# A change to a kernel

A Trainium2 kernel in raw Bass. Each change is traced through the code before it is run; then its result is given, and at the end why.

## The inputs

From the reference program:

~~~python
D_MODEL = 1024
BATCH = 1
SEQ = 1024
DEPTH = 1
RWKV_HEADS = 8
RWKV_HEAD_DIM = 64
RWKV_DIM = RWKV_HEADS * RWKV_HEAD_DIM
DECAY_LORA = 64
ICLR_LORA = 64
GATE_LORA = 128
RWKV_GN_EPS = 64e-5
FOX_HEADS = 8
FOX_HEAD_DIM = 64
FOX_DIM = FOX_HEADS * FOX_HEAD_DIM
Q_BLOCK = 128
SSM_HEADS = 16
SSM_HEAD_DIM = 64
SSM_DIM = SSM_HEADS * SSM_HEAD_DIM
SSM_GROUPS = 2
SSM_STATE = 128
CONV_WIDTH = 4
SSD_CHUNK = 128
SSM_CONV_DIM = SSM_DIM + 2 * SSM_GROUPS * SSM_STATE
NORM_EPS = 1e-5
N_BRANCHES = 3
RWKV_COLS = 3 * RWKV_DIM + DECAY_LORA + ICLR_LORA + GATE_LORA
FOX_COLS = 3 * FOX_DIM + FOX_HEADS
SSM_COLS = SSM_DIM + SSM_CONV_DIM + SSM_HEADS
GATE_COLS = N_BRANCHES * D_MODEL
OFF_FOX = RWKV_COLS
OFF_SSM = OFF_FOX + FOX_COLS
OFF_GATE = OFF_SSM + SSM_COLS
IN_COLS = OFF_GATE + GATE_COLS
N_EXPERTS = 32
N_EXPERT_GROUPS = 4
EXPERTS_PER_GROUP = N_EXPERTS // N_EXPERT_GROUPS
TOP_K = 2
D_EXPERT = 512
DISPATCH_BLOCK = 128
DEEPNORM_ALPHA = (2 * DEPTH) ** 0.25
~~~

The reference program's inputs, by name, type and shape:

~~~text
x: float32 [1, 1024, 1024]
w_in: float32 [1, 1024, 8984]
rwkv_mu: float32 [1, 1792]
rwkv_w0: float32 [1, 512]
rwkv_w_up: float32 [1, 64, 512]
rwkv_a0: float32 [1, 512]
rwkv_a_up: float32 [1, 64, 512]
rwkv_g_up: float32 [1, 128, 512]
rwkv_k_k: float32 [1, 512]
rwkv_k_a: float32 [1, 512]
rwkv_r_k: float32 [1, 512]
rwkv_gn_g: float32 [1, 512]
rwkv_gn_b: float32 [1, 512]
fox_f_bias: float32 [1, 8]
ssm_conv_w: float32 [1, 4, 1536]
ssm_conv_b: float32 [1, 1536]
ssm_dt_bias: float32 [1, 16]
ssm_a_log: float32 [1, 16]
ssm_d: float32 [1, 16]
ssm_norm_g: float32 [1, 1024]
gate_bias: float32 [1, 3, 1024]
w_br_rwkv: float32 [1, 512, 1024]
w_br_fox: float32 [1, 512, 1024]
w_br_ssm: float32 [1, 1024, 1024]
w_out: float32 [1, 1024, 1024]
ln1_g: float32 [1, 1024]
ln1_b: float32 [1, 1024]
router_w: float32 [1024, 32]
router_bias: float32 [32]
exp_w_gate: float32 [1, 32, 1024, 512]
exp_w_up: float32 [1, 32, 1024, 512]
exp_w_down: float32 [1, 32, 512, 1024]
ln2_g: float32 [1, 1024]
ln2_b: float32 [1, 1024]
~~~

## The kernel

This version passes the check below. Parts that the changes do not touch are left out, as marked.

~~~python
from contextlib import ExitStack
import numpy as np
import concourse.bass as bass
from concourse import mybir
F32 = mybir.dt.float32
F32R = mybir.dt.float32r
BF16 = mybir.dt.bfloat16
I32 = mybir.dt.int32
U32 = mybir.dt.uint32
ALU = mybir.AluOpType
ACT = mybir.ActivationFunctionType
AX = mybir.AxisListType
P = 128
# ... lines 14 to 16 left out
NT = T // P
HALF = 512
RH, HD = 8, 64
RT = RH * HD // P
FH = 8
SH, SG, SN = 16, 2, 128
ST = SH * HD // P
# ... lines 24 to 26 left out
DE = 512
FF = DE // P
# ... lines 29 to 40 left out
GATES_IN_SI = [3 * KD - 2, 3 * KD - 1]
GATES_IN_RI, GATES_IN_RC, GATE_IN_FA, GATE_IN_RO = [KD + 5, KD + 6], [KD + 7], KD + 4, KD + 3
# ... lines 43 to 99 left out
    def sb(self, name, shape, dt=F32):
        return self.ctx.enter_context(self.nc.sbuf_tensor(f"{self.stage}_sb_{name}", shape, dt))
# ... lines 102 to 130 left out
def split(eng, high, low, full, rounded, count, done, stood):
# ... lines 132 to 134 left out
    eng.tensor_tensor(low, full, high, ALU.subtract).then_inc(done, 1)
class SplitWeights:
# ... lines 137 to 150 left out
    def cut(self, pool, t, b):
        pool.wait_ge(self.used, t + 1)
        pool.wait_ge(self.loaded, t * 16 + 16)
        split(pool, self.high[b][:, :, :], self.low[b][:, :, :], self.full[:, :, :], self.rounded, t + 1, self.ready,
              self.stood)
# ... lines 156 to 158 left out
class HalvedWeights:
# ... lines 160 to 175 left out
    def cut(self, pool, t, j):
        n = 2 * t + j
        if t >= 2:
            pool.wait_ge(self.used, t - 1)
        pool.wait_ge(self.loaded, n * 16 + 16)
        at = slice(j * self.HK, (j + 1) * self.HK)
        split(pool, self.high[t % 2][:, at, :], self.low[t % 2][:, at, :], self.full[:, :, :], self.rounded, n + 1, self.ready,
              self.stood)
# ... lines 184 to 186 left out
class UnitWeights:
# ... lines 188 to 202 left out
    def cut(self, pool, u, j):
        pool.wait_ge(self.used, u - 1)
        pool.wait_ge(self.loaded, u * 16 + 16)
        split(pool, self.high[j][:, :, :], self.low[j][:, :, :], self.full[:, :, :], self.rounded, u + 1, self.ready, self.stood)
# ... lines 207 to 261 left out
def rwkv_inputs(nc, k):
    with Space(nc, "ri") as s:
# ... lines 264 to 306 left out
        with s.block() as block:
# ... lines 308 to 524 left out
            def _(act):
# ... lines 526 to 544 left out
                def sigmoids(i):
# ... lines 546 to 548 left out
                    nc.scalar.activation(sg, flat(ps_x), ACT.Sigmoid, bias=col(k, "w0", i)).then_inc(sg_ready, 1)
# ... lines 550 to 552 left out
                    nc.scalar.activation(rate, flat(ps_t), ACT.Sigmoid, bias=col(k, "a0", i)).then_inc(rate_ready, 1)
# ... lines 554 to 564 left out
                for i in range(RT):
# ... lines 566 to 578 left out
                    nc.scalar.activation(e_pos, cc, ACT.Exp, scale=-KAPPA).then_inc(exps_ready, 1)
                    act.wait_ge(exps_ready, 4 * i + 1)
                    nc.scalar.activation(e_neg, cc, ACT.Exp, scale=KAPPA).then_inc(exps_ready, 1)
                    nc.scalar.activation(e_ex, cx, ACT.Exp, scale=-KAPPA).then_inc(exps_ready, 1)
                    nc.scalar.activation(k.decays[:, i, :], span[:, :], ACT.Exp, scale=-KAPPA).then_inc(exps_ready, 1)
# ... lines 584 to 588 left out
                    nc.scalar.activation(sq[:, :], sq[:, :], ACT.Exp, scale=-0.5).then_inc(norm_ready, 1)
# ... lines 590 to 623 left out
                def keep_ahead(n, ps, to):
                    act.wait_ge(projected, GATE_AT + n + 1)
                    nc.scalar.activation(to, flat(ps), ACT.Sigmoid, bias=col(k, "gate_bias", ahead[n])).then_inc(ahead_kept, 1)
# ... lines 627 to 710 left out
def rwkv_chunks(nc, k):
    with Space(nc, "rc") as s:
# ... lines 713 to 716 left out
        gate = k.room[:, KD + 1, :]
# ... lines 718 to 727 left out
        ps_p, ps_y = s.ps("p", [P, HALF]), s.ps("y", [P, HALF])
# ... lines 729 to 756 left out
        with s.block() as block:
# ... lines 758 to 789 left out
            def _(pe):
                mm = nc.tensor.matmul
# ... lines 792 to 911 left out
            def _(dve):
# ... lines 913 to 918 left out
                def step(front, back):
# ... lines 920 to 930 left out
                    if back is not None:
                        bc, bb = back[0], back[1]
                        dve.wait_ge(s_done, bc + 1)
                        tt(state[1 - bb][:, :, :], ps_p[:, 0:RT * HD].rearrange("p (t d) -> p t d", d=HD),
                           k.decays[:, :, bass.ds(bc, 1)].to_broadcast([P, RT, HD]), ALU.mult).then_inc(s_scaled, 1)
# ... lines 936 to 945 left out
            def _(act):
                copy = nc.scalar.copy
                def through(back, n):
# ... lines 949 to 953 left out
                    elif n == 1:
                        act.wait_ge(u_done, bc + 1)
                        copy(u[:, :, :].rearrange(flat), ps_y[:, :]).then_inc(u_copied, 1)
# ... lines 957 to 977 left out
                def keep_gate(c):
# ... lines 979 to 982 left out
                    nc.scalar.activation(gate, ps_g[:, :, :].rearrange("p a b -> p (a b)"), ACT.Sigmoid,
                                         bias=col(k, "gate_bias", g)).then_inc(gate_kept, 1)
                    act.wait_ge(gate_kept, c + 1)
                    act.dma_start(k.gates_d[bass.ds(g, 1)].rearrange("o p t -> (o p) t"), gate).then_inc(gate_out, 16)
# ... lines 987 to 1003 left out
def rwkv_merge(nc, k):
    with Space(nc, "ro") as s:
# ... lines 1006 to 1008 left out
        eps = s.sb("eps", [P, 1])
# ... lines 1010 to 1012 left out
        gate = [k.room[:, KD + b, :] for b in range(2)]
# ... lines 1014 to 1030 left out
        with s.block() as block:
            @block.sync
            def _(sp):
# ... lines 1034 to 1041 left out
                def gates(i):
                    if i >= 2:
                        sp.wait_ge(merged, i - 1)
                    sp.dma_start(gate[i % 2], k.gates_d[i]).then_inc(gate_loaded[i % 2], 16)
# ... lines 1046 to 1124 left out
            def _(act):
# ... lines 1126 to 1129 left out
                for i in range(RT):
# ... lines 1131 to 1142 left out
                    nc.scalar.activation(sd[i % 2][:, :], sd[i % 2][:, :], ACT.Exp, scale=-0.5).then_inc(sd_ready, 1)
# ... lines 1144 to 1153 left out
            def _(dve):
                nc.vector.memset(eps[:, :], RWKV_EPS).then_inc(eps_set, 1)
# ... lines 1156 to 1162 left out
                def remain(i):
                    dve.wait_ge(o_rounded, i + 1)
                    nc.vector.tensor_tensor(low_o[:, i, :], k.rwkv_oT[:, i, :], high_o[:, i, :], ALU.subtract).then_inc(o_ready, 1)
# ... lines 1166 to 1182 left out
                for i in range(KD):
# ... lines 1184 to 1187 left out
                    nc.vector.tensor_tensor(k.merged[:, i, :], gate[i % 2], flat(ps_m[i % 2]), ALU.mult).then_inc(merged, 1)
                dve.wait_ge(merged, KD)
DT_AT, SMALL = 32, 48
def fox_project(nc, k):
    with Space(nc, "fp") as s:
# ... lines 1193 to 1201 left out
        bias, a_exp = s.sb("bias", [SMALL, 1]), s.sb("a_exp", [SMALL, 1])
# ... lines 1203 to 1223 left out
        with s.block() as block:
            @block.sync
            def _(sp):
# ... lines 1227 to 1229 left out
                sp.dma_start(bias[fs, :], k.f_bias).then_inc(bias_in, 16)
                sp.dma_start(bias[ds, :], k.dt_bias).then_inc(bias_in, 16)
# ... lines 1232 to 1289 left out
            def _(act):
# ... lines 1291 to 1297 left out
                nc.scalar.activation(ln[:, :], ab[:, :], ACT.Exp).then_inc(log_done, 1)
                act.wait_ge(log_done, 1)
                nc.scalar.activation(ln[:, :], ln[:, :], ACT.Ln, bias=1.0).then_inc(log_done, 1)
                act.wait_ge(bias_in, 48)
                nc.scalar.activation(a_exp[ds, :], a_exp[ds, :], ACT.Exp).then_inc(a_ready, 1)
# ... lines 1303 to 1305 left out
                nc.scalar.activation(ln[ds, :], sums[ds, :], ACT.Exp).then_inc(grown, 1)
# ... lines 1307 to 1312 left out
                nc.scalar.activation(k.dec[:, :, :], k.dec[:, :, :], ACT.Exp).then_inc(dec_ready, 1)
                nc.scalar.activation(k.end[:, :, :], ps_end, ACT.Exp).then_inc(dec_ready, 1)
                act.wait_ge(dec_ready, 2)
            @block.gpsimd
            def _(pool):
# ... lines 1318 to 1320 left out
                for t in range(2, 2 * pairs):
                    w.cut(pool, t, t % 2)
# ... lines 1323 to 1326 left out
                w.cut(pool, 2 * pairs, 0)
                pool.wait_ge(w.ready, 2 * pairs + 2)
            @block.vector
            def _(dve):
# ... lines 1331 to 1333 left out
                v.memset(bias[:, :], 0.0).then_inc(cleared, 1)
                v.memset(a_exp[:, :], 0.0).then_inc(cleared, 1)
                v.tensor_copy(last_row[:, :], mat(k, "ident")[:, P - 1:P].to_broadcast([P, P])).then_inc(row_ready, 1)
                def keep_low(n):
                    dve.wait_ge(copied, n + 1)
                    dve.wait_ge(stored[n % 2], 32 * (n // 2) + 32)
                    v.scalar_tensor_tensor(qk_low[n % 2][:, :], ps[n % 2][:, :, :].rearrange("p a b -> p (a b)"),
                                           HD ** -0.5 if n < pairs else 1.0, qk_high[n % 2][:, :], ALU.mult, ALU.subtract
# ... lines 1342 to 1348 left out
                link(v.tensor_scalar(raw[:, :], ps_s[0:SMALL, :, :].rearrange("p a b -> p (a b)"), bias[:, :], None, ALU.add))
# ... lines 1350 to 1359 left out
                link(v.tensor_tensor(raw[fs, :], raw[fs, :], ln[fs, :], ALU.subtract))
# ... lines 1361 to 1364 left out
                v.tensor_tensor(c_low[:, :], sums[fs, :], c_high[:, :], ALU.subtract).then_inc(c_ready, 1)
# ... lines 1366 to 1369 left out
                for n, t in ((0, k.dt_tok), (1, k.cums_tok)):
                    v.tensor_copy(t[:, :, :], ps_tok[:, :, n * SH:(n + 1) * SH]).then_inc(tok_copied, 1)
                dve.wait_ge(tok_copied, 2)
                dve.wait_ge(end_done, 1)
                v.tensor_tensor(k.dec[:, :, :], ps_end, k.cums_tok[:, :, :], ALU.subtract).then_inc(dec_arg, 1)
                dve.wait_ge(dec_arg, 1)
def fox_attend(nc, k):
    with Space(nc, "fa") as s:
# ... lines 1378 to 1390 left out
        gate = w[:, :, :].rearrange("p a c -> p (a c)")
# ... lines 1392 to 1417 left out
        with s.block() as block:
# ... lines 1419 to 1437 left out
            def _(pe):
# ... lines 1439 to 1441 left out
                mm = nc.tensor.matmul
                pe.wait_ge(consts, 6)
                def score(h, b, n):
# ... lines 1445 to 1448 left out
                    for lo in range(0, end, HALF):
                        hi = min(lo + HALF, end)
                        mm(ps_s[n % 2][:, lo:hi], q_both[b][:, q:q + P], k_high[b][:, lo:hi], start=True, stop=False,
                           skip_group_check=True)
                        mm(ps_s[n % 2][:, lo:hi], q_high[b][:, q:q + P], k_low[b][:, lo:hi], start=False, stop=(hi < end),
                           skip_group_check=True)
                    mm(ps_s[n % 2][:, q:q + P], eye[:, :], far[:, :], start=False, stop=True,
# ... lines 1456 to 1468 left out
                def times_v(h, b, n):
# ... lines 1470 to 1476 left out
                    for j in range(i + 1):
                        for a in range(P // QW):
                            qs = slice(a * QW, (a + 1) * QW)
                            m = mm(ps_o[n % 2][qs, 0:HD], pt[n % 2][:, j, qs], v_now[b][:, j, :],
# ... lines 1481 to 1508 left out
            def _(act):
# ... lines 1510 to 1512 left out
                nc.scalar.activation(gate, ps_t[:, :, :].rearrange("p c t -> p (c t)"), ACT.Sigmoid,
                                     bias=col(k, "gate_bias", GATE_IN_FA)).then_inc(gate_kept, 1)
                act.wait_ge(gate_kept, 1)
                act.dma_start(k.gates_d[GATE_IN_FA], gate).then_inc(gate_out, 16)
# ... lines 1517 to 1521 left out
                def head(h, b):
                    for n in range(NT):
# ... lines 1524 to 1531 left out
                        nc.scalar.activation(p[n % 2][:, 0:end], ps_s[n % 2][:, 0:end], ACT.Exp, bias=neg_max[n % 2][:, :],
# ... lines 1533 to 1559 left out
                nc.vector.tensor_scalar(far[:, :], mat(k, "before"), NEG, None, ALU.mult).then_inc(consts, 1)
# ... lines 1561 to 1604 left out
def ssm_inputs(nc, k):
    with Space(nc, "si") as s:
# ... lines 1607 to 1617 left out
        n_turned = NCONV - SG
# ... lines 1619 to 1624 left out
        with s.block() as block:
# ... lines 1626 to 1659 left out
            def _(act):
# ... lines 1661 to 1668 left out
                def body(t, b, turn):
# ... lines 1670 to 1675 left out
                    if turn and isinstance(t, int):
                        act.wait_ge(turned, t + 3)
                        nc.scalar.copy(k.ssm_tok[:, :, bass.ts(t, P)], ps_t[:, :, :]).then_inc(turn_copied, 1)
# ... lines 1679 to 1683 left out
                nc.scalar.activation(out[0][:, :], ps[0][:, :, :].rearrange("p a b -> p (a b)"), ACT.Sigmoid,
                                     bias=col(k, "gate_bias", GATES_IN_SI[0])).then_inc(gate_kept, 1)
# ... lines 1686 to 1689 left out
            def _(pool):
# ... lines 1691 to 1695 left out
                w.cut(pool, 1, 1)
                with pool.Fori(0, NCONV // 2 - 1) as i:
                    for b in range(2):
                        w.cut(pool, 2 * i + b + 2, b)
                        keep(2 * i + b, b)
                w.cut(pool, NCONV, 0)
                keep(NCONV - 2, 0)
                w.cut(pool, NCONV + 1, 1)
                keep(NCONV - 1, 1)
                w.cut(pool, NCONV + 2, 0)
# ... lines 1706 to 1708 left out
            def _(dve):
# ... lines 1710 to 1725 left out
                def scale(t):
                    dve.wait_ge(turned, t + 3)
                    x = ps_t[:, :, :].rearrange("p c (h d) -> p c h d", d=HD)
                    dt = k.dt_tok[:, :, bass.ts(t, 2)].unsqueeze(3).to_broadcast([P, NT, 2, HD])
                    nc.vector.tensor_tensor(k.ssm_tok[:, :, bass.ts(t, P)].rearrange("p c (h d) -> p c h d", d=HD), x, dt,
# ... lines 1731 to 1741 left out
                for t in range(ST + 1, NCONV):
                    body(t, t % 2, True)
def ssm_mix(nc, k):
    PAIRS, PER = SH // 2, ST // SG
    with Space(nc, "sm") as s:
        lm = [k.mixer_oT[:, b, :].rearrange("p (c t) -> p c t", t=P) for b in range(2)]
        grow = k.mixer_oT[:, 2, :]
# ... lines 1749 to 1764 stand in the diff
        def y(i):
            return k.ssm[:, i, :]
        def flat(p):
            return p[:, :, :].rearrange("p a b -> p (a b)")
        def adds_before(i):
            return i // PER * (PER - 2) + max(0, min(i % PER, PER - 1) - 1)
        with s.block() as block:
            @block.sync
# ... lines 1773 to 1779 stand in the diff
                    if i >= 1:
                        sp.wait_ge(grow_added, i)
                    for n in range(2):
                        sp.dma_start(grow[n * HD:(n + 1) * HD, :], k.ssm_c[1, 2 * i + n:2 * i + n + 1, :].partition_broadcast(HD)
                                     ).then_inc(grow_in, 16)
                w.start(sp)
                rows(0)
                rows(1)
                growth(0)
                w.load(sp, k, 1, 0, T_Z + 1)
                w.load(sp, k, 1, 1, T_Z + 1)
                for i in range(PAIRS):
                    tile = T_Z + i + 2 if i + 2 < PAIRS else T_GATE + 2 * KD
                    if i + 2 <= PAIRS:
                        w.load(sp, k, i + 2, 0, tile)
# ... lines 1795 to 1803 stand in the diff
                for g, ps in ((0, ps_y), (1, ps_f)):
                    for c in range(NT):
                        q = slice(c * P, (c + 1) * P)
                        m = mm(ps[:, c, :], k.ssm[:, ST + g, q], k.ssm[:, ST + SG + g, q], start=True, stop=True)
                    m.then_inc(cb_done, 1)
                def gate(i, half):
                    if i >= 1:
                        pe.wait_ge(silu_done, i)
                    else:
                        pe.wait_ge(ahead_kept, 1)
                    m = w.project(nc, k, ps_z, i, (half,))
                    if half == 1:
                        m.then_inc(z_done, 1)
                def states(i):
                    g = i // PER
                    pe.wait_ge(xd_ready, i + 1)
                    if i >= 1:
                        pe.wait_ge(st_ready, i)
                    if i == PER + 1:
                        pe.wait_ge(root_done, 1)
                    for c in range(NT - 1):
                        m = mm(ps_d[:, c, :], k.ssm_tok[:, c, SH * HD + g * SN:SH * HD + (g + 1) * SN], xd[:, c, :],
                               start=True, stop=True)
                    m.then_inc(d_done, 1)
                def carried(i):
                    g = i // PER
                    pe.wait_ge(st_ready, i + 1)
                    if i == 0:
                        pe.wait_ge(cb_masked, SG)
                    else:
                        pe.wait_ge(carried_grown, i)
# ... lines 1835 to 1850 stand in the diff
                    pe.wait_ge(squared, PER * (g + 1))
                    pe.wait_ge(st_ready, min(PER * (g + 1) + 1, PAIRS))
                    for half in range(2):
                        at = slice(half * HALF, (half + 1) * HALF)
                        out = flat(ps_d)[:, at]
                        mm(out, mat(k, "ones"), acc[:, at], start=True, stop=False)
                        m = mm(out, mat(k, "ones"), zs[:, at], start=False, stop=True)
                    m.then_inc(summed, 1)
                for i in range(PAIRS):
                    gate(i, 0)
# ... lines 1861 to 1879 stand in the diff
                        j = (i - 1) % PER
                        if j == 0:
                            act.wait_ge(squared, i)
                        elif j < PER - 1:
                            act.wait_ge(acc_added, adds_before(i))
                        else:
                            act.wait_ge(summed, i // PER)
                    else:
                        act.wait_ge(ahead_out, 16)
                    nc.scalar.activation(zs[:, :], flat(ps_z), ACT.Silu).then_inc(silu_done, 1)
                def square(i):
                    act.wait_ge(gated, i + 1)
                    if i == PER:
                        act.wait_ge(normed, PER)
                    to = acc if i % PER == 0 else zs
                    nc.scalar.activation(to[:, :], y(i), ACT.Square).then_inc(squared, 1)
                def root(g):
                    act.wait_ge(summed, g + 1)
                    nc.scalar.activation(acc[:, :], flat(ps_d), ACT.Ln, bias=eps[:, :], scale=1.0 / (PER * P)
                                         ).then_inc(root_done, 1)
                    act.wait_ge(root_done, g + 1)
                    nc.scalar.activation(acc[:, :], acc[:, :], ACT.Exp, scale=-0.5).then_inc(inv_done, 1)
                nc.scalar.activation(zs[:, :], flat(ps_z), ACT.Sigmoid, bias=col(k, "gate_bias", GATES_IN_SI[1])
                                     ).then_inc(ahead_kept, 1)
# ... lines 1904 to 1945 stand in the diff
                                    ALU.mult).then_inc(cb_masked, 1)
                def scale_x(i):
                    if i >= 1:
                        dve.wait_ge(d_done, i)
                    for n in range(2):
                        h = 2 * i + n
# ... lines 1952 to 1963 stand in the diff
                        dve.wait_ge(carried_done, i)
                    v.tensor_copy(st[:, 1, :], ps_d[:, 0, :]).then_inc(link_s, 1)
                    for c in range(1, NT - 1):
                        dve.wait_ge(link_s, i * (2 * NT - 5) + 2 * c - 1)
                        for n in range(2):
                            q = slice(n * HD, (n + 1) * HD)
                            m = v.scalar_tensor_tensor(st[:, c + 1, q], st[:, c, q], k.end[:, c, 2 * i + n:2 * i + n + 1],
                                                       ps_d[:, c, q], ALU.mult, ALU.add)
                            if c < NT - 2:
                                m.then_inc(link_s, 1)
                    m.then_inc(st_ready, 1)
                def grown(i):
                    dve.wait_ge(carried_done, i + 1)
# ... lines 1977 to 1983 stand in the diff
                    v.tensor_tensor(y(i)[:, P:T], y(i)[:, P:T], grow[:, P:T], ALU.add).then_inc(grow_added, 1)
                def gate(i):
                    dve.wait_ge(silu_done, i + 1)
                    dve.wait_ge(grow_added, i + 1)
                    v.tensor_tensor(y(i), y(i), zs[:, :], ALU.mult).then_inc(gated, 1)
                def norm(g):
                    dve.wait_ge(inv_done, g + 1)
                    dve.wait_ge(squared, PER * (g + 1))
                    for j in range(PER):
# ... lines 1993 to 2012 stand in the diff
                dve.wait_ge(grow_added, PAIRS)
def merge_branch(nc, k, n, made):
    n_c, at, o = RT, n * RT, k.mixer_oT
    with Space(nc, f"mg{n}") as s:
        w_b = s.sb("w_b", [P, RT, P])
        high_b, low_b = ([s.sb(f"{m}_b{b}", [P, RT, P], F32R) for b in range(2)] for m in ("high", "low"))
        high_o, low_o = ([t[:, c, :] for c in range(RT)] for t in (s.sb("high_o", [P, RT, T], F32R),
                                                                  s.sb("low_o", [P, RT, T], F32R)))
        gate = k.room[:, KD, :]
# ... lines 2022 to 2038 left out
        with s.block() as block:
# ... lines 2040 to 2060 left out
            def _(pool):
                def cut(i, b):
                    if 1 <= i < n_own:
                        w.cut(pool, i, b)
                    pool.wait_ge(b_done, i + 1)
                    pool.wait_ge(b_in, i * 16 + 16)
                    split(pool, high_b[b][:, :, :], low_b[b][:, :, :], w_b[:, :, :], b_rounded, i + 1, b_ready, b_stood)
                tiles(pool, cut)
                pool.wait_ge(g_done, n_own + 2)
                w.cut(pool, n_own, 0)
# ... lines 2071 to 2091 left out
            def _(act):
                act.sem_inc(g_ready, 2)
                def sigmoid(i, b):
# ... lines 2095 to 2098 left out
                    nc.scalar.activation(gate, flat(ps_g[b]), ACT.Sigmoid, bias=col(k, "gate_bias", i + n * KD)
# ... lines 2100 to 2113 left out
            def _(dve):
                dve.sem_inc(termed, 2)
                dve.sem_inc(merged, 2)
                for c in range(n_c):
                    dve.wait_ge(o_rounded, c + 1)
                    nc.vector.tensor_tensor(low_o[c], o[:, c, :], high_o[c], ALU.subtract).then_inc(o_ready, 1)
                dve.wait_ge(before_in, 16)
                def term(i, b):
                    if i < n_own:
                        g = gate
# ... lines 2124 to 2139 left out
def merge_ssm(nc, k):
    gates = [k.mixer_oT[:, c, :] for c in range(RT)] + [k.ssm[:, ST + c, :] for c in range(NCONV - ST)]
    with Space(nc, "mg2") as s:
# ... lines 2143 to 2148 left out
        PER = ST // SG
        last, eps = k.ssm[:, ST - 1, :], s.sb("eps", [P, 1])
# ... lines 2151 to 2154 left out
        with s.block() as block:
# ... lines 2156 to 2166 left out
            def _(pool):
                for t in range(1, n_own + KD):
                    w.cut(pool, t, t % 2)
# ... lines 2170 to 2201 left out
            def _(act):
# ... lines 2203 to 2209 left out
                nc.scalar.activation(k.ssm_acc[:, :], flat(ps[3]), ACT.Ln, bias=eps[:, :], scale=1.0 / (PER * P)
                                     ).then_inc(root_done, 1)
                act.wait_ge(root_done, 1)
                nc.scalar.activation(k.ssm_acc[:, :], k.ssm_acc[:, :], ACT.Exp, scale=-0.5).then_inc(inv_done, 1)
                for i in range(n_own):
                    act.wait_ge(used, i + 3)
                    nc.scalar.activation(gates[i], flat(ps[i % 4]), ACT.Sigmoid, bias=col(k, "gate_bias", 2 * KD + i)
                                         ).then_inc(gate_kept, 1)
                    if i == n_own - 2:
                        act.wait_ge(used, n_own + 2)
                        act.wait_ge(normed, PER)
# ... lines 2221 to 2223 left out
            def _(dve):
                nc.vector.memset(eps[:, :], NORM_EPS).then_inc(eps_set, 1)
# ... lines 2226 to 2228 left out
                for t in range(PER, ST):
                    nc.vector.scalar_tensor_tensor(k.ssm[:, t, :], k.ssm[:, t, :], col(k, "norm_g", t), k.ssm_acc[:, :],
                                                   ALU.mult, ALU.mult).then_inc(normed, 1)
                dve.wait_ge(normed, PER)
                for c in range(ST):
                    dve.wait_ge(o_rounded, c + 1)
                    nc.vector.tensor_tensor(k.x_low[:, c, :], k.ssm[:, c, :], k.x_high[:, c, :], ALU.subtract).then_inc(o_ready, 1)
# ... lines 2236 to 2249 left out
def layer_norm(nc, dve, link, r, out, ln, mv, stats, sd, halves, stood, aggregated, wait_root):
# ... lines 2251 to 2256 left out
    link(v.scalar_tensor_tensor(r[:, :], r[:, :], mv[:, 0:1], ln[:, 0, :], ALU.subtract, ALU.mult))
# ... lines 2258 to 2260 left out
def choose_experts(nc, k, link, bias, grids, rows, lo, hi):
    v, n_t = nc.vector, hi - lo
    tt, ts = v.tensor_tensor, v.tensor_scalar
    idx_of, cand, eq, sel, oh1, oh2 = (t[:, lo:hi, :] for t in (*grids, k.sel, *k.chosen))
    best, first, score, g1 = (t[:, 0:n_t * EG] for t in rows)
    def first_of_max(values, index, n, width, one_hot, value, take_out=None):
        shape = [P, n, width]
        link(v.tensor_reduce(value, values, AX.X, ALU.max))
        link(tt(one_hot, values, value.unsqueeze(2).to_broadcast(shape), ALU.is_lt))
        link(v.scalar_tensor_tensor(one_hot, one_hot, float(P), index, ALU.mult, ALU.add))
        link(v.tensor_reduce(first[:, 0:n], one_hot, AX.X, ALU.min))
        link(tt(one_hot, index, first[:, 0:n].unsqueeze(2).to_broadcast(shape), ALU.is_equal))
# ... lines 2273 to 2276 left out
    link(tt(sel, k.aff[:, lo:hi, :], bias[:, :].unsqueeze(1).to_broadcast([P, n_t, E]), ALU.add))
# ... lines 2278 to 2284 left out
    link(v.tensor_copy(by_group(eq), score.unsqueeze(2).to_broadcast([P, n_t * EG, EPG])))
    link(tt(cand, sel, eq, ALU.mult))
    link(ts(eq, eq, 1.0, -NEG, ALU.subtract, ALU.mult))
# ... lines 2288 to 2290 left out
def out_project(nc, k):
    with Space(nc, "op") as s:
# ... lines 2293 to 2301 left out
        stats, mv, sd, eps = s.sb("stats", [P, 2, 6]), s.sb("mv", [P, 2]), s.sb("sd", [P, 1]), s.sb("eps", [P, 1])
# ... lines 2303 to 2324 left out
        with s.block() as block:
# ... lines 2326 to 2357 left out
            def _(pe):
                mm = nc.tensor.matmul
# ... lines 2360 to 2379 left out
                def logits(t, b):
                    pe.wait_ge(turn_copied, t + 3)
                    pe.wait_ge(logits_copied, t + 1)
                    for c in range(KD):
                        m = mm(ps_l[b][:, 0:E], xt[b][:, c, :], w_r[:, c, :], start=(c == 0), stop=(c == KD - 1))
# ... lines 2385 to 2403 left out
                for n in range(IDLE_PRODUCTS):
                    mm(ps[0][:, n % 2, :], high[1][:, n % KD, :], w_high[:, n % KD, 0:HALF], start=True, stop=True)
# ... lines 2406 to 2408 left out
            def _(act):
# ... lines 2410 to 2417 left out
                def root(t):
                    act.wait_ge(aggregated, t + 1)
                    nc.scalar.activation(sd[:, :], mv[:, 1:2], ACT.Sqrt, bias=eps[:, :]).then_inc(root_done, 1)
# ... lines 2421 to 2428 left out
                root(0)
                root(1)
# ... lines 2431 to 2434 left out
                with act.Fori(1, NT // 2 - 1) as i:
                    for b in range(2):
                        root(2 * i + b)
# ... lines 2438 to 2445 left out
                nc.scalar.activation(warm[:, :], eps[:, :], ACT.Sqrt).then_inc(table_in, 1)
# ... lines 2447 to 2450 left out
                nc.scalar.activation(warm[:, :], eps[:, :], ACT.Sigmoid).then_inc(table_in, 1)
# ... lines 2452 to 2457 left out
            def _(dve):
                v = nc.vector
                v.memset(eps[:, :], LN_EPS).then_inc(eps_set, 1)
# ... lines 2461 to 2469 left out
                for n in range(KD // 2):
                    at = slice(2 * n, 2 * n + 2)
                    dve.wait_ge(w_rounded, n + 1)
                    v.tensor_tensor(w_low[:, at, :], w_parts[n], w_high[:, at, :], ALU.subtract).then_inc(w_ready, 1)
# ... lines 2474 to 2502 left out
def route(nc, k):
    with Space(nc, "rt") as s:
# ... lines 2505 to 2509 left out
        before = s.sb("before", [P, NT + 1, E])
# ... lines 2511 to 2525 left out
        with s.block() as block:
            @block.vector
            def _(dve):
# ... lines 2529 to 2564 left out
                for j in range(2):
# ... lines 2566 to 2568 left out
                    tt(at_place[:, j], iota[:, :].unsqueeze(1).to_broadcast([P, NT, P]),
                       place[:, :, j:j + 1].to_broadcast([P, NT, P]), ALU.is_equal).then_inc(listed, 1)
# ... lines 2571 to 2583 left out
            def _(pe):
                mm = nc.tensor.matmul
                pe.wait_ge(picked, 2)
                mm(ps_count[:, 0:E], mat(k, "ones"), before[:, NT, :], start=True, stop=True).then_inc(counted, 1)
                mm(ps_rank[:, :, :], mat(k, "before"), both[:, :, :], start=True, stop=False)
                mm(ps_rank[:, :, :], mat(k, "ones"), before[:, 0:NT, :], start=False, stop=True).then_inc(ranked, 1)
# ... lines 2590 to 2621 left out
def experts(nc, k):
    with Space(nc, "ex") as s:
        high, low = k.high, [s.sb(f"low{n}", [P, KD * DE], F32R) for n in range(3)]
        xb = k.xb
        gate, h = s.sb("gate", [P, DE]), s.sb("h", [P, DE])
        xt, ht = ([s.sb(f"{n}{i}", [P, c, P], F32R) for i in range(2)] for n, c in (("xt", KD), ("ht", FF)))
        y = [s.sb(f"y{b}", [P, D]) for b in range(2)]
        ps_x, ps_y = s.ps("x", [P, KD, P]), s.ps("y", [P, 2, HALF])
# ... lines 2630 to 2647 left out
        with s.block() as block:
# ... lines 2649 to 2768 left out
            def _(act):
# ... lines 2770 to 2780 left out
                def silu(e):
                    act.wait_ge(used[0], e + 2)
                    act.wait_ge(h_ready, e + 1)
                    nc.scalar.activation(gate[:, :], ps_g[:, :], ACT.Silu).then_inc(silu_done, 1)
# ... lines 2785 to 2788 left out
                def keep_y(e, b):
                    act.wait_ge(used[2], e + 2)
                    act.wait_ge(y_free, e + 1)
                    nc.scalar.copy(y[b][:, :], ps_y[:, :, :].rearrange("p a b -> p (a b)")).then_inc(y_kept, 1)
# ... lines 2793 to 2822 left out
            def _(dve):
# ... lines 2824 to 2830 left out
                def low_w(e, b, part):
                    for half in range(2):
                        dve.wait_ge(high_ready[part], 2 * e + 1 + half)
                        nc.vector.tensor_tensor(part_half(low[part], half), part_half(k.landed[part], half),
                                                part_half(high[part], half), ALU.subtract).then_inc(low_ready[part], 1)
                def times_up(e):
# ... lines 2837 to 2840 left out
                    nc.vector.tensor_tensor(h[:, :], gate[:, :], ps_u[:, :], ALU.mult).then_inc(h_ready, 1)
# ... lines 2842 to 2879 left out
                nc.vector.tensor_tensor(last_ht[1], ps_h[:, :, :], last_ht[0], ALU.subtract).then_inc(last_h_ready, 1)
# ... lines 2881 to 2883 left out
def overflow_experts(nc, k):
    with Space(nc, "ov") as s:
        w_g, w_u, w_d = s.sb("w_g", [P, KD, DE]), s.sb("w_u", [P, KD, DE]), s.sb("w_d", [P, FF, D])
        xb, idx, row, w_idx = k.xb[0], s.sb("idx", [P, 1], U32), s.sb("row", [P, 1], U32), s.sb("w_idx", [P, 1], U32)
        xt, gate, h, ht = s.sb("xt", [P, KD, P]), s.sb("gate", [P, DE]), s.sb("h", [P, DE]), s.sb("ht", [P, FF, P])
        y = s.sb("y", [P, D])
        ps_x, ps_y = s.ps("x", [P, KD, P]), s.ps("y", [P, 2, HALF])
# ... lines 2891 to 2907 left out
        with s.block() as block:
# ... lines 2909 to 2926 left out
            def _(pe):
                mm = nc.tensor.matmul
                def body(j):
# ... lines 2930 to 2947 left out
                    m.then_inc(d_done, 1)
                blocks(pe, body)
            @block.scalar
            def _(act):
                def body(j):
# ... lines 2953 to 2955 left out
                    nc.scalar.activation(gate[:, :], ps_g[:, :], ACT.Silu).then_inc(silu_done, 1)
                blocks(act, body)
            @block.vector
            def _(dve):
                def body(j):
                    dve.wait_ge(silu_done, j + 1)
                    dve.wait_ge(gu_done, 2 * j + 2)
                    nc.vector.tensor_tensor(h[:, :], gate[:, :], ps_u[:, :], ALU.mult).then_inc(h_ready, 1)
                    dve.wait_ge(h_turned, j + 1)
                    nc.vector.tensor_copy(ht[:, :, :], ps_h[:, :, :]).then_inc(h_copied, 1)
                    dve.wait_ge(d_done, j + 1)
                    nc.vector.tensor_copy(y[:, :], ps_y[:, :, :].rearrange("p a b -> p (a b)")).then_inc(y_kept, 1)
                blocks(dve, body)
def combine(nc, k):
    with Space(nc, "cb") as s:
# ... lines 2971 to 2975 left out
        total, less, spread, sd = ([s.sb(f"{n}{b}", [P, 1]) for b in range(2)] for n in ("total", "less", "spread", "sd"))
        eps = s.sb("eps", [P, 1])
# ... lines 2978 to 2984 left out
        with s.block() as block:
# ... lines 2986 to 3035 left out
            def _(dve):
                v = nc.vector
                v.memset(eps[:, :], LN_EPS).then_inc(eps_set, 1)
# ... lines 3039 to 3079 left out
def trunk(nc, aps, stages=None):
    k = Trunk(aps)
    with ExitStack() as ctx:
        def sb(name, shape, dt=F32):
            return ctx.enter_context(nc.sbuf_tensor(name, shape, dt))
# ... lines 3085 to 3093 left out
        room = early.enter_context(nc.sbuf_tensor("room", [P, NCONV - SG, T], F32))
# ... lines 3095 to 3148 left out
def lay_out(inputs):
# ... lines 3150 to 3152 left out
    gate = ssm + 2576
# ... lines 3154 to 3196 left out
~~~

## The check

Each version is built for the chip and then run in the instruction-level simulator with its race detector on. The run must end, and the outputs must be finite and agree with the reference within bounds. A version can fail by a data race, a semaphore race, a deadlock, NaN or inf, wrong values, a read of memory that it has not written, or a refusal by the build. The simulator fills memory that was never written with NaN and refuses most reads of bytes that still belong to an earlier tile.

## Change 1, to the kernel above

~~~diff
--- before.py
+++ after.py
@@ -1749,16 +1749,16 @@
         xd = k.mixer_oT[:, 3, :].rearrange("p (c t) -> p c t", t=P)
         st = s.sb("st", [P, NT, P])
         zs, acc = k.ssm_zs, k.ssm_acc
-        eps = s.sb("eps", [P, 1])
+        eps, started = s.sb("eps", [P, 1]), s.sb("started", [P, NT, SH])
         cb = k.ssm[:, ST:ST + SG, :].rearrange("p g (c t) -> p g c t", t=P)
         ps_z = k.ps_z
         ahead_kept, ahead_out = s.sem("ahead_kept"), s.sem("ahead_out")
         ps_y, ps_f, ps_d = (s.ps(n, [P, NT, P]) for n in ("y", "f", "d"))
         lm_in = [s.sem(f"lm_in{b}") for b in range(2)]
-        (grow_in, cb_done, cb_masked, xd_ready, arg_ready, l_ready, m_ready, d_done, st_ready, carried_done,
+        (grow_in, cb_done, cb_masked, xd_ready, starts_ready, l_ready, m_ready, d_done, st_ready, carried_done,
          carried_grown, diag_done, y_taken, grow_added, z_done, silu_done, gated, squared, acc_added, summed, root_done,
          inv_done, normed, eps_set, link_s) = (s.sem(n) for n in (
-             "grow_in", "cb_done", "cb_masked", "xd_ready", "arg_ready", "l_ready", "m_ready", "d_done", "st_ready",
+             "grow_in", "cb_done", "cb_masked", "xd_ready", "starts_ready", "l_ready", "m_ready", "d_done", "st_ready",
              "carried_done", "carried_grown", "diag_done", "y_taken", "grow_added", "z_done", "silu_done", "gated", "squared",
              "acc_added", "summed", "root_done", "inv_done", "normed", "eps_set", "link_s"))
         w = HalvedWeights(s, z_done, k)
@@ -1773,7 +1773,7 @@
             def _(sp):
                 def rows(h):
                     if h >= 2:
-                        sp.wait_ge(diag_done, h - 1)
+                        sp.wait_ge(diag_done, h // 2)
                     sp.dma_start(lm[h % 2][:, :, :].rearrange("p c t -> p (c t)"), k.ssm_c[0, h:h + 1, :].partition_broadcast(P)
                                  ).then_inc(lm_in[h % 2], 16)
                 def growth(i):
@@ -1795,9 +1795,10 @@
                     if i + 1 < PAIRS:
                         rows(2 * i + 2)
                         rows(2 * i + 3)
-                        growth(i + 1)
                     if i + 2 <= PAIRS:
                         w.load(sp, k, i + 2, 1, tile)
+                    if i + 1 < PAIRS:
+                        growth(i + 1)
             @block.tensor
             def _(pe):
                 mm = nc.tensor.matmul
@@ -1835,16 +1836,17 @@
                     for c in range(1, NT):
                         m = mm(ps_f[:, c, :], st[:, c, :], k.ssm[:, ST + SG + g, c * P:(c + 1) * P], start=True, stop=True)
                     m.then_inc(carried_done, 1)
-                def inside(h):
-                    i, b = h // 2, h % 2
-                    pe.wait_ge(m_ready, h + 1)
+                def inside(i):
+                    pe.wait_ge(m_ready, 2 * i + 2)
                     if i == 0:
                         pe.wait_ge(cb_masked, SG)
                     else:
                         pe.wait_ge(y_taken, i)
                     for c in range(NT):
-                        m = mm(ps_y[b * HD:(b + 1) * HD, c, :], k.ssm_tok[:, c, h * HD:(h + 1) * HD], lm[b][:, c, :],
-                               start=True, stop=True)
+                        for b in range(2):
+                            h = 2 * i + b
+                            m = mm(ps_y[b * HD:(b + 1) * HD, c, :], k.ssm_tok[:, c, h * HD:(h + 1) * HD], lm[b][:, c, :],
+                                   start=True, stop=True)
                     m.then_inc(diag_done, 1)
                 def sums(g):
                     pe.wait_ge(acc_added, (PER - 2) * (g + 1))
@@ -1861,19 +1863,21 @@
                     if i == 0:
                         states(0)
                     carried(i)
-                    inside(2 * i)
+                    gate(i, 1)
                     if i == PER:
                         sums(0)
-                    gate(i, 1)
-                    inside(2 * i + 1)
+                    inside(i)
                     if i + 1 < PAIRS:
                         states(i + 1)
             @block.scalar
             def _(act):
                 act.wait_ge(eps_set, 1)
+                act.wait_ge(starts_ready, 1)
                 def spread(h):
-                    act.wait_ge(arg_ready, h + 1)
-                    nc.scalar.activation(lm[h % 2][:, :, :], lm[h % 2][:, :, :], ACT.Exp).then_inc(l_ready, 1)
+                    act.wait_ge(lm_in[h % 2], 16 * (h // 2) + 16)
+                    for c in range(NT):
+                        m = nc.scalar.activation(lm[h % 2][:, c, :], lm[h % 2][:, c, :], ACT.Exp, bias=started[:, c, h:h + 1])
+                    m.then_inc(l_ready, 1)
                 def silu(i):
                     act.wait_ge(z_done, i + 1)
                     if i >= 1:
@@ -1904,42 +1908,39 @@
                 act.wait_ge(ahead_kept, 1)
                 act.dma_start(k.gates_d[GATES_IN_SI[1]], zs[:, :]).then_inc(ahead_out, 16)
                 spread(0)
+                spread(1)
                 for i in range(PAIRS):
                     if i >= 1:
                         square(i - 1)
-                    spread(2 * i + 1)
+                    silu(i)
+                    if i == PER:
+                        root(0)
                     if i + 1 < PAIRS:
                         spread(2 * i + 2)
-                    if i == PER:
-                        root(0)
-                    silu(i)
+                        spread(2 * i + 3)
             @block.gpsimd
             def _(pool):
                 tt = nc.gpsimd.tensor_tensor
-                def mask(h):
-                    pool.wait_ge(l_ready, h + 1)
-                    pool.wait_ge(cb_masked, SG)
-                    tt(lm[h % 2][:, :, :], lm[h % 2][:, :, :], cb[:, h // (SH // SG)], ALU.mult).then_inc(m_ready, 1)
                 def add(i):
                     if i % PER in (1, 2):
                         pool.wait_ge(squared, i + 1)
                         if i % PER == 2:
                             pool.wait_ge(acc_added, adds_before(i))
                         tt(acc[:, :], acc[:, :], zs[:, :], ALU.add).then_inc(acc_added, 1)
-                mask(0)
+                for j in range(2):
+                    w.cut(pool, 1, j)
                 for i in range(PAIRS):
-                    for j in range(2):
-                        w.cut(pool, i + 1, j)
                     if i >= 1:
                         add(i - 1)
-                    mask(2 * i + 1)
-                    if i + 1 < PAIRS:
-                        mask(2 * i + 2)
+                    if i + 2 <= PAIRS:
+                        for j in range(2):
+                            w.cut(pool, i + 2, j)
                 pool.wait_ge(w.ready, 2 * PAIRS + 2)
             @block.vector
             def _(dve):
                 v = nc.vector
                 v.memset(eps[:, :], NORM_EPS).then_inc(eps_set, 1)
+                v.tensor_scalar(started[:, :, :], k.cums_tok[:, :, :], -1.0, None, ALU.mult).then_inc(starts_ready, 1)
                 for g, ps in ((0, ps_y), (1, ps_f)):
                     dve.wait_ge(cb_done, g + 1)
                     v.tensor_tensor(cb[:, g], ps[:, :, :], mat(k, "before_or_at").unsqueeze(1).to_broadcast([P, NT, P]),
@@ -1952,12 +1953,12 @@
                         m = v.tensor_tensor(xd[:, :, n * HD:(n + 1) * HD], k.ssm_tok[:, :, h * HD:(h + 1) * HD],
                                             k.dec[:, :, h:h + 1].to_broadcast([P, NT, HD]), ALU.mult)
                     m.then_inc(xd_ready, 1)
-                def argument(h):
-                    dve.wait_ge(lm_in[h % 2], 16 * (h // 2) + 16)
-                    for c in range(NT):
-                        m = v.tensor_scalar(lm[h % 2][:, c, :], lm[h % 2][:, c, :], k.cums_tok[:, c, h:h + 1], 0.0,
-                                            ALU.subtract, ALU.min)
-                    m.then_inc(arg_ready, 1)
+                def mask(h):
+                    dve.wait_ge(l_ready, h + 1)
+                    if h == 0:
+                        dve.wait_ge(cb_masked, SG)
+                    v.scalar_tensor_tensor(lm[h % 2][:, :, :], lm[h % 2][:, :, :], 1.0, cb[:, h // (SH // SG)], ALU.min, ALU.mult
+                                           ).then_inc(m_ready, 1)
                 def scan(i):
                     dve.wait_ge(d_done, i + 1)
                     if i >= 1:
@@ -1977,7 +1978,7 @@
                     dve.wait_ge(grow_in, 32 * i + 32)
                     v.tensor_tensor(grow[:, P:T], grow[:, P:T], flat(ps_f)[:, P:T], ALU.mult).then_inc(carried_grown, 1)
                 def take(i):
-                    dve.wait_ge(diag_done, 2 * i + 2)
+                    dve.wait_ge(diag_done, i + 1)
                     v.scalar_tensor_tensor(y(i), y(i), col(k, "ssm_d", i), flat(ps_y), ALU.mult, ALU.add).then_inc(y_taken, 1)
                     dve.wait_ge(y_taken, i + 1)
                     dve.wait_ge(carried_grown, i + 1)
@@ -1993,20 +1994,20 @@
                         t = PER * g + j
                         v.scalar_tensor_tensor(y(t), y(t), col(k, "norm_g", t), acc[:, :], ALU.mult, ALU.mult).then_inc(normed, 1)
                 scale_x(0)
-                argument(0)
-                argument(1)
                 scan(0)
+                mask(0)
+                mask(1)
                 for i in range(PAIRS):
+                    if i + 1 < PAIRS:
+                        scale_x(i + 1)
                     grown(i)
                     if i + 1 < PAIRS:
-                        scale_x(i + 1)
-                        argument(2 * i + 2)
+                        scan(i + 1)
                     take(i)
                     if i + 1 < PAIRS:
-                        scan(i + 1)
+                        mask(2 * i + 2)
+                        mask(2 * i + 3)
                         gate(i)
-                    if i + 1 < PAIRS:
-                        argument(2 * i + 3)
                     if i == PER:
                         norm(0)
                 dve.wait_ge(normed, PER)
~~~

### Trace

1. The hunks, in order.
- H1: new SBUF tile `started` [P, NT, SH] fp32.
- H2: semaphore `arg_ready` renamed `starts_ready`.
- H3: `rows(h)` waits `diag_done >= h // 2`.
- H4: `growth(i + 1)` moves behind the second `w.load`.
- H5: `inside` handles both heads of a pair, with one `diag_done` per pair.
- H6: PE order becomes carried, gate half 1, sums, inside. `spread` waits on `lm_in` and applies Exp per chunk with bias `started`.
- H7: ACT order changes. `mask` leaves Pool, the cuts are reordered, and DVE writes `started`.
- H8: `argument` is removed. `mask` on DVE does min 1.0, then times `cb`.
- H9: `take` waits `diag_done >= i + 1`.
- H10: DVE order changes.

Constants: T = 1024, NT = 8, PAIRS = 8, ST = 8, PER = 4.

2. `started`. Its size is 8 × 16 × 4 = 512 bytes per partition, which is small. DVE writes all of it from `k.cums_tok`, which `fox_project` fills, and increments `starts_ready`. ACT waits `starts_ready >= 1` before any `spread`. The bias `started[:, c, h:h + 1]` is a [P, 1] SBUF pointer, which ACTIVATE accepts. The write precedes the first read.

3. The `lm` cycle. The chain is DMA (`lm_in`), ACT Exp (`l_ready`), DVE mask (`m_ready`), PE `inside` (`diag_done`), then the next DMA.
- h = 2 and h = 3 wait `diag_done >= 1`, that is `inside(0)`, which read both `lm[0]` and `lm[1]`.
- h = 14 and h = 15 wait 7, that is `inside(6)`.
- `spread(h)` waits 16, 16, 32, 32, up to 128 for h = 15. Each buffer has its own semaphore with one DMA in flight.
- `inside(i)` waits `m_ready >= 2i + 2`, and 16 masks give 16.
- The single increment sits on the last matmul. The Trainium skill, "TensorE: Matmul & The Clock Gate", states that matmuls complete in program order.
- The eight Exp instructions touch disjoint chunks and carry the increment on the last, the same shape the removed `argument` had.

The counts agree at both ends.

4. PSUM in `inside`. The two heads write partitions 0–63 and 64–127 of the same columns with `start=True, stop=True`. These are different quadrants, and nothing accumulates. `ps_y` is rewritten only after `y_taken >= i`, and `take(i)` reads it after `diag_done >= i + 1`. `mask(0)` waits `cb_masked >= 2` before it reads `cb`, and later masks follow that wait on the same queue. `scalar_tensor_tensor` has two SBUF inputs, both starting at partition 0, which is legal.

5. Can the new orders deadlock?
- DVE: `scale_x(i + 1)` needs `d_done >= i + 1` from `states(i)`, which PE issues in trip i − 1. `grown(i)` needs `carried(i)`, which needs `scan(i)` from the previous trip. `scan(i + 1)` needs `states(i + 1)`, which PE issues after `inside(i)`, whose masks DVE issued in trip i − 1.
- `grown(i)` needs `growth(i)`. SP issues it in trip i − 1 after `grow_added >= i` from `take(i − 1)`. Ahead of it stand `rows(2i)` and `rows(2i + 1)`, which need `inside(i − 1)`. All of these come earlier.
- `mask(2i + 2)` needs ACT to pass `square(i − 1)`, which needs `gate(i − 1)` from DVE trip i − 1, and `silu(i)`, which needs PE `gate(i, 1)`, issued before `inside(i)`.
- `silu(2)` waits `acc_added >= adds_before(2) = 1`, that is Pool `add(1)`. Pool issues it in trip 2, after `cut(3)`. `cut(3)` waits `used >= 2`, and `used` is taken to be `z_done`, as passed to `HalvedWeights`. That count comes from `gate(1, 1)`, so it is met.
- i = 4: `silu(4)` has j = 3 and waits `summed >= 1`. `sums(0)` follows `gate(4, 1)` and needs `acc_added >= 2`, `squared >= 4` and `st_ready >= 5`. `square(3)` precedes `silu(4)`, and `scan(4)` runs in DVE trip 3. `gate(4, ·)` itself waits `silu_done >= 4`.
- `states(5)` waits on `root(0)`, which ACT issues right after `silu(4)`. That needs nothing from DVE trip 4.
- `square(4)` waits `normed >= 4` from `norm(0)` at the end of DVE trip 4, whose masks need `spread(10)` and `spread(11)` from ACT trip 4, issued earlier.

`w.load` and `w.project` are left out. No cycle shows in the printed lines.

6. Other buffers.
- `xd`: `scale_x(i + 1)` waits for `states(i)` to finish reading.
- `st`: `scan(i + 1)` waits `carried_done >= i + 1`.
- `ps_d`: `states(i + 1)` waits `st_ready >= i + 1`, and `sums(0)` waits 5.
- `zs`: `silu(i)` is tied to `square(i − 1)` through `squared`, `acc_added` or `summed`, and `square(i − 1)` waited on `gated >= i`.
- The cuts still run t = 1 to 8, so the final `ready` count of 18 stands. `cut(t)` into buffer t % 2 waits `used >= t − 1`.

These hold.

7. The numbers. The old code formed min(cum[t] − cum[s], 0) and then took Exp, so the Exp input was never positive. The new code takes Exp of cum[t] − cum[s] unclamped and clamps afterwards. The old clamp shows that the cumulative sums fall along the sequence, so for t < s the argument is positive, equal to the decay summed between t and s within one chunk, up to 127 steps. The question is whether it can pass about 88.7, where fp32 exp overflows. That takes a mean dt·|A| of about 0.7 per step in any one of 16 heads and 8 chunks. The initial values of A and `dt_bias` are not printed. `dt` appears to be a softplus of a projection (Exp then Ln with bias 1.0), and |A| is `exp` of a parameter. For a layer of this form with 16 heads, a product of that size in the fastest head is likely.

8. What follows an overflow. ACT writes +inf into `lm`. `mask` then forms min(inf, 1.0) = 1.0 and multiplies by `cb`, which `before_or_at` has zeroed at those positions, giving 0. The order `ALU.min, ALU.mult` therefore keeps inf × 0 away, and the outputs would be right. For t ≥ s, min(exp(x), 1) equals exp(min(x, 0)). The inf still exists in SBUF as the output of the activation and as an input of the DVE instruction. The Trainium skill does not say whether the simulator stops on a non-finite intermediate value. The failure class covers inf on the way as well as in the outputs.

9. Weighing. The synchronisation closes at every printed place, and the final values match the old formula. The riskiest new access for ordering is the `lm` reload, closed by `sp.wait_ge(diag_done, h // 2)`. The one open fault is the removed clamp ahead of Exp, which is data-dependent and the same on every schedule. If the inputs give a decay above 88.7 within a chunk, inf appears in `lm` at an early `spread`. The forecast is inf on the way, with a pass as the close alternative should the decays be small or the intermediate be tolerated.

Verdict before the run: it produces NaN or inf (chance of passing: 47 in 100).

### Result

The version produced NaN or inf.

~~~text
NonfiniteError: dt.float32@mixer_oT_set:[[4096, 128], [1, 128]]_acted has 3506 nonfinite elements, 21.39892578125%
~~~

## Trying a fix

Steps 7 and 8 found this. The 128 columns of `mixer_oT_set` in the message are one chunk of `lm`, written by `ACT.Exp` with bias `started`; 3506 of its 128 × 128 elements overflowed. `ALU.min` comes after `Exp`; the clamp has to stand before it.

~~~diff
--- before.py
+++ after.py
@@ -1750,5 +1750,5 @@
         st = s.sb("st", [P, NT, P])
         zs, acc = k.ssm_zs, k.ssm_acc
-        eps, started = s.sb("eps", [P, 1]), s.sb("started", [P, NT, SH])
+        eps = s.sb("eps", [P, 1])
         cb = k.ssm[:, ST:ST + SG, :].rearrange("p g (c t) -> p g c t", t=P)
         ps_z = k.ps_z
@@ -1873,10 +1873,12 @@
             def _(act):
                 act.wait_ge(eps_set, 1)
-                act.wait_ge(starts_ready, 1)
                 def spread(h):
                     act.wait_ge(lm_in[h % 2], 16 * (h // 2) + 16)
                     for c in range(NT):
-                        m = nc.scalar.activation(lm[h % 2][:, c, :], lm[h % 2][:, c, :], ACT.Exp, bias=started[:, c, h:h + 1])
-                    m.then_inc(l_ready, 1)
+                        m = nc.scalar.activation(lm[h % 2][:, c, :], lm[h % 2][:, c, :], ACT.Relu,
+                                                 bias=k.cums_tok[:, c, h:h + 1], scale=-1.0)
+                    m.then_inc(starts_ready, 1)
+                    act.wait_ge(starts_ready, h + 1)
+                    nc.scalar.activation(lm[h % 2][:, :, :], lm[h % 2][:, :, :], ACT.Exp, scale=-1.0).then_inc(l_ready, 1)
                 def silu(i):
                     act.wait_ge(z_done, i + 1)
@@ -1941,5 +1943,4 @@
                 v = nc.vector
                 v.memset(eps[:, :], NORM_EPS).then_inc(eps_set, 1)
-                v.tensor_scalar(started[:, :, :], k.cums_tok[:, :, :], -1.0, None, ALU.mult).then_inc(starts_ready, 1)
                 for g, ps in ((0, ps_y), (1, ps_f)):
                     dve.wait_ge(cb_done, g + 1)
~~~

`Relu` of cum[s] − cum[t], then `Exp` with scale −1.0, gives exp(min(cum[t] − cum[s], 0)), so no `Exp` input is positive. `starts_ready` now rises once per head, and ACT waits for `h + 1` before it rereads `lm`; no engine's order changes, and DVE stays free of the subtraction. The risks are `Relu` as a function not used in the printed lines, and a fault in the new order that the overflow hid. Both look small. Chance of passing: 85 in 100.

The patched version passed the check.

The run confirms that a clamp ahead of `Exp` removes the non-finite values and that the change's new order passes with it; it was not run on a chip. The patch cures the fault. It gives up `started` and the subtraction fused into `Exp`: ACT makes eight `Relu` passes over chunks, a wait on `starts_ready`, then one `Exp`. `ALU.min` with 1.0 in `mask` is now redundant and could go.

## Why change 1 failed

The deciding rule comes from the message: the simulator stops on a non-finite activation result, even an intermediate one. Before the change, `ALU.subtract, ALU.min` against 0.0 in `argument` kept the input of `Exp` at or below zero.

By the code, `mask` would turn +inf into 1.0 before the multiply by `cb`, so likely only the checker objects; not run on a chip.

The trace in hindsight. Steps 7 and 8 decided it. Step 7's overflow point near 88.7 gives its threshold (88.7 / 127 = 0.70 per step).

Step 7 guessed the size of dt·|A|, whose values are not printed, and took the sign of the sums from the old clamp; the message and the pass with the clamp back in front bear the guess out. Step 8's doubt is settled: an intermediate inf is enough to fail. Its claim that the outputs would be right is not run, since the failing version stopped early.

Steps 5 and 6 rested on left-out lines: `used` taken as `z_done`, `w.load`, `w.project` and the `ready` count. The patched version ran to the end with the same order of PE, DVE, Pool and SP, which supports their finding that no deadlock or race stands there. The write of `started` in step 2 is not in that version, so its pass says nothing about that write.

To carry over. When a change moves a clamp from before an Exp activation to after it, bound the unclamped argument at every position, also at those that are masked later; the simulator stops on an inf in the activation's output even if the next instruction would remove it.
